# A change to a kernel

A Trainium2 kernel in raw Bass. Each change is traced through the code before it is run; then its result is given, and at the end why.

## The inputs

From the reference program:

~~~python
D_MODEL = 1024
BATCH = 1
SEQ = 256
DEPTH = 1
D_MIX = D_MODEL
D_CONV = D_MIX // 2
CONV_GROUPS = 8
D_GLA = D_MIX - D_CONV
GLA_HEADS = 4
HEAD_V = D_GLA // GLA_HEADS
HEAD_K = HEAD_V // 2
D_GLA_K = GLA_HEADS * HEAD_K
GATE_RANK = 16
GATE_NORMALIZER = 16.0
CHUNK = 64
D_FF = 2816
CONV_WIDTH = 3
EPS = 1e-6
SPLIT_SIZES = (D_CONV, D_CONV, D_CONV,
               D_GLA_K, D_GLA_K, D_GLA, D_GLA,
               GATE_RANK, GATE_RANK)
D_IN = sum(SPLIT_SIZES)
QBLK = 128
P_DIM = 256
MLA_HEADS = 8
Q_LORA = 256
KV_LORA = 128
NOPE_D = 64
ROPE_D = 32
V_D = 64
ROPE_THETA = 10000.0
ML_HEADS = 4
ML_HD = 128
ML_W = ML_HEADS * ML_HD
CONV_K = 4
MIX_W = MLA_HEADS * V_D + ML_W
IN_W = Q_LORA + KV_LORA + ROPE_D + ML_W + ML_W + ML_HEADS + ML_HEADS
N_GROUPS = 4
EXPERTS_PER_GROUP = 8
N_EXPERTS = N_GROUPS * EXPERTS_PER_GROUP
TOP_K = 2
D_EXPERT = 256
MOE_BLK = 128
_drawn_inputs = setup_inputs
def setup_inputs(seed=0):
    out = dict(first_inputs(seed))
    for name, value in second_inputs(seed + 1).items():
        if name != "x":
            out[name + "_2"] = value
    return out
def setup_inputs(seed=0):
    import zlib
    import numpy as np
    out = dict(_drawn_inputs(seed))
    spreads = {}
    factors = {'gate_bias_fwd': 2.871,
     'gate_bias_bwd': 2.804,
     'q_norm_g_2': 8.0,
     'kv_norm_g_2': 7.984,
     'conv_b_2': 3.882,
     'b_igate_2': 64.0,
     'mh_norm_g_2': 13.791,
     'ml_skip_2': 24.863,
     'b_router_group_2': 64.0,
     'b_router_expert_2': 42.057,
     'norm_ple_g_2': 64.0,
     'norm_ffn_g_2': 6.189}
    for name, (base, spread) in spreads.items():
        noise = np.random.default_rng([zlib.crc32(name.encode()), seed]).standard_normal(out[name].shape)
        drawn = base * np.exp(spread * noise) if base else spread * noise
        out[name] = jnp.asarray(drawn.astype(out[name].dtype))
    for name, factor in factors.items():
        out[name] = (out[name] * factor).astype(out[name].dtype)
    return out
~~~

## The kernel

This version passes the check below. Parts that the changes do not touch are left out, as marked.

~~~python
from contextlib import ExitStack
import numpy as np
import concourse.bass as bass
from concourse import mybir
F32 = mybir.dt.float32
F32R = mybir.dt.float32r
BF16 = mybir.dt.bfloat16
I32 = mybir.dt.int32
ALU = mybir.AluOpType
ACT = mybir.ActivationFunctionType
AX = mybir.AxisListType.X
P = 128
SEQ = 256
TB = SEQ // P
D = 1024
KD = D // P
# ... lines 17 to 19 left out
CH = 64
# ... lines 21 to 50 left out
def build(nc, a, out):
    with ExitStack() as ctx:
        sems = {}
        STEPS = {
# ... lines 55 to 61 stand in the diff
                         ("pw_done", 4), ("half_back", 1)),
            "act_mix1": (("lr_ready", 1), ("q_ready", 1), ("ln_ready", 1), ("k_ready", 1), ("v_ready", 2),
# ... lines 64 to 68 left out
                         ("floor_ready", 1), ("raw_ready", 3), ("wexp_ready", 1), ("raw_late", 3), ("wexp_late", 3),
                         ("mv_ready", 2), ("e_ready", 6), ("pT_ready", 1), ("ple_turned", 2)),
# ... lines 71 to 84 stand in the diff
                          ("pw_ready", 4)),
        }
        shared = {}
        for group, steps in STEPS.items():
            base = 0
            for step, count in steps:
                shared[step] = (group, base)
                base += count
        def at(name, n):
            return n + shared[name][1] if name in shared else n
        def sig(name):
            name = shared[name][0] if name in shared else name
            if name not in sems:
                sems[name] = ctx.enter_context(nc.semaphore(name))
            return sems[name]
        def sb(name, shape, dt=F32):
            return ctx.enter_context(nc.sbuf_tensor(name, shape, dt))
        ps = ctx.enter_context(nc.psum_tensor("ps", [P, 8, 512], F32))
        x_tok = sb("x_tok", [P, TB, D])
        hh_at = -(-nc.sbuf_base // 32) * 32
        hh = sb("hh", [P, 2 * TB * D])
        hn = hh[:, 0:TB * D].rearrange("p (b d) -> p b d", b=TB)
        hT = hh[:, TB * D:2 * TB * D].rearrange("p (k t) -> p k t", k=KD)
# ... lines 108 to 124 left out
        stat = sb("stat", [P, 64])
        small = sb("small", [P, 48])
        cw = sb("cw", [P, 132])[:]
        arena_at = -(-nc.sbuf_base // 32) * 32
        NAR = 19072 - (arena_at // 4 + 19072) % 8
        arena = sb("arena", [P, NAR])
# ... lines 131 to 133 left out
        def rounded(name, base, word, n):
            return nc.alloc_sbuf_tensor_at(name, [P, n], F32R, offset=base + 4 * word).ap()
# ... lines 136 to 140 left out
        off = [0]
        def take(n):
            o = off[0]
            off[0] += n
            assert off[0] <= NAR, off
            return arena[:, o:o + n]
        def v3(t, a_):
            return t.rearrange("p (a b) -> p a b", a=a_)
# ... lines 149 to 182 left out
        h1 = [v3(rounded("h1_high", junk_at, 0, 2 * D), KD), v3(rounded("h1_low", hh_at, 0, 2 * D), KD)]
        y1 = [v3(rounded("y1_high", arena_at, NAR - UNIT, 2 * D), KD), v3(rounded("y1_low", hh_at, 2 * D, 2 * D), KD)]
        off[0] = 0
        iot0 = take(SEQ + CAP + 1)
        iot = iot0[:, 1:]
        ustrict = take(P)
# ... lines 189 to 192 left out
        quarter = v3(take(32), 2)
        pos = take(2)
        off[0] += -off[0] % 8
# ... lines 196 to 204 stand in the diff
        PTOK = off[0] - 512
        frow3 = tmpP.rearrange("p a b c -> p (a b c)")[0:44, 0:3 * P].rearrange("r (t c) -> r t c", t=3)
        FRONT = NAR - 4 * UNIT
        assert off[0] <= FRONT
        off[0] = FRONT
# ... lines 210 to 213 left out
        KEEP = off[0]
        assert (arena_at // 4 + KEEP) % 8 == 0
        w_up_parts = rounded("w_up_parts", arena_at, KEEP, 8192).rearrange("p (c part k n) -> p c part k n", c=4, part=2, k=KD)
        w_up_hl = [w_up_parts[:, :, part] for part in range(2)]
        uact_hl = [v4(t, 2, 2) for t in split_pair("uact", arena_at, KEEP + 8192, 1024)]
        hT_hl = [v3(t, KD) for t in split_pair("hT", W_at, 0, 2048)]
# ... lines 220 to 222 left out
        off[0] = KEEP
        csq = take(256)
        nmax, rsum = (v3(take(16), TB) for _ in range(2))
        off[0] += 16
        off[0] += 208
# ... lines 228 to 237 left out
        kTa = v3(take(2048), A_HEADS)
        assert off[0] <= KEEP + UNIT
# ... lines 240 to 246 stand in the diff
        off[0] = KEEP + 2 * UNIT
        szT = v3(take(1024), 4)
# ... lines 249 to 251 left out
        assert off[0] <= NAR
        off[0] = FRONT
        qTa = v3(take(2048), A_HEADS)
        v2 = v4(take(TB * A_HEADS * (VD + 1)), TB, A_HEADS)
        gat = v3(take(3 * 256), 3)
        assert off[0] <= KEEP
# ... lines 258 to 262 left out
        SA = ((0, 0, 4, 4), (1, 0, 2, 6), (1, 2, 2, 7), (0, 4, 4, 5), (1, 4, 2, 0), (1, 6, 2, 1))
        ST = ((0, 0, 2), (0, 2, 2), (1, 0, 4), (0, 4, 2), (0, 6, 2), (1, 4, 4))
        ST_BANK = (3, 7, 0, 1, 3, 7)
        PV = ((0, 0, 4), (0, 1, 5), (1, 0, 6), (1, 1, 7))
# ... lines 267 to 285 left out
        off[0] = ROUTE
# ... lines 287 to 339 left out
        def par_c(name, i, n=1):
            c = col[name] + i
            return par[:, c:c + n]
# ... lines 343 to 384 left out
        OUT_PARTS = ((0, 0, 512, 5), (1, 0, 512, 7), (0, 512, 1024, 4), (1, 512, 768, 6), (1, 768, 1024, 0))
# ... lines 386 to 405 left out
        KV_AT = (((5, 0), (1, 0), (5, 256)), ((0, 0), (6, 0), (0, 256)))
# ... lines 407 to 410 left out
        def _(sp):
# ... lines 412 to 523 left out
            for b, half, name, count in ((0, 1, "out_half", 1), (0, 0, "out_half", 2), (1, 0, "out_ready", 1), (1, 1, "out_half", 3)):
                sp.wait_ge(sig(name), count)
                o = slice(512 * half, 512 * half + 512)
                sp.dma_start(out[0, b * P:(b + 1) * P, o], hn[:, b, o]).then_inc(sig("stored"), 16)
            sp.wait_ge(sig("stored"), 64)
        @block.gpsimd
        def _(pool):
# ... lines 531 to 542 left out
            pool.affine_select(out=mask2[:, 0, :], in_=mask2[:, 0, :], compare_op=ALU.is_ge, fill=0.0, base=0,
                               pattern=[[1, P]], channel_multiplier=-1).then_inc(sig("mask_cut"), 1)
            pool.affine_select(out=mask2[:, 1, :], in_=mask2[:, 1, :], compare_op=ALU.is_ge, fill=0.0, base=0,
                               pattern=[[-1, P]], channel_multiplier=1).then_inc(sig("mask_cut"), 1)
            pool.wait_ge(sig("mask_cut"), 2)
            pool.affine_select(out=mask2[:, :, 0:CH], in_=mask2[:, :, 0:CH], compare_op=ALU.is_ge, fill=0.0,
                               base=CH - 1, pattern=[[0, 2], [0, CH]], channel_multiplier=-1).then_inc(sig("mask_cut"), 1)
            pool.affine_select(out=mask2[:, :, CH:P], in_=mask2[:, :, CH:P], compare_op=ALU.is_ge, fill=0.0,
                               base=-CH, pattern=[[0, 2], [0, CH]], channel_multiplier=1).then_inc(sig("mask_cut"), 1)
            pool.wait_ge(sig("dense_high"), 1)
            pool.tensor_tensor(piece(panel_hl(0)[1], 0, 0), piece(panel(0), 0, 0),
                               piece(panel_hl(0)[0], 0, 0).bitcast(F32), ALU.subtract).then_inc(sig("q_low"), 1)
# ... lines 555 to 561 stand in the diff
            for i in range(ROPE // 2):
                inv = float(np.float32(1.0) / np.float32(np.float32(THETA) ** (np.float32(2 * i) / np.float32(ROPE))))
                pool.memset(invf[:, i:i + 1], inv).then_inc(sig("cleared2"), 1)
                n += 1
                pool.wait_ge(sig("cleared2"), n)
# ... lines 567 to 585 stand in the diff
            pool.memset(mrow[0:1, P:3 * P], NEG).then_inc(sig("mask_built"), 1)
            pool.wait_ge(sig("down_high"), 2 * (NPAIR - 1) + 1)
            pool.tensor_tensor(last_dn[1][0], DN[0][:, 0], last_dn[0][0].bitcast(F32), ALU.subtract).then_inc(sig("last_low"), 1)
            pool.wait_ge(sig("last_low"), at("last_low", 1))
            pool.wait_ge(sig("mlp_done"), 1)
            pool.memset(xmT[:, :, 0:3], 0.0).then_inc(sig("edges_ready"), 1)
# ... lines 592 to 598 stand in the diff
                o = (slice(None), slice(2 * q, 2 * q + 2))
                pool.wait_ge(sig("dense_high"), 32 + 8 + n + 1)
                pool.tensor_tensor(wo_low[h][o], PAN[4 + h][o], wo_part(h, q).bitcast(F32), ALU.subtract).then_inc(sig("dense_rest"), 1)
# ... lines 602 to 610 left out
            pool.tensor_tensor(xcT[:], xcT[:], par_c("ml_skip_2", 0, 4).unsqueeze(2).broadcast_to([P, 4, SEQ]), ALU.mult)                .then_inc(sig("gates_folded"), 1)
            pool.tensor_tensor(szT[:], szT[:], par_c("mh_norm_g_2", 0, 4).unsqueeze(2).broadcast_to([P, 4, SEQ]), ALU.mult)                .then_inc(sig("gates_folded"), 1)
# ... lines 613 to 622 left out
            for b in range(TB):
                pool.wait_ge(sig("std_ready"), 2 * 4 + b + 1)
                pool.tensor_scalar(stat[:, 16 + b:17 + b], stat[:, 16 + b:17 + b], EPS, None, ALU.add).then_inc(sig("step_clear"), 1)
                pool.wait_ge(sig("step_clear"), 4 + b)
                pool.tensor_tensor(stat[:, 18 + b:19 + b], stat[:, 16 + b:17 + b], minus_half, ALU.pow).then_inc(sig("rple_ready"), 1)
            for b in range(TB):
                pool.wait_ge(sig("sum_ready"), b + 1)
                pool.tensor_tensor(stat[:, 22 + b:23 + b], small[:, 38 + b:39 + b], minus_half, ALU.pow).then_inc(sig("ms_ready"), 1)
        @block.scalar
        def _(act):
# ... lines 633 to 650 left out
            def hand_over(r, b):
                n = 2 * r + b
                for h in range(2):
# ... lines 654 to 657 left out
                    act.activation(junk[:, 512 * h:512 * h + 512], ps[:, 4 + 2 * b + h, :], ACT.Square, scale=D ** -0.5,
                                   accum_out=stat[:, 60 + h:61 + h]).then_inc(sig("ysq_ready"), 1)
                if n == 3:
                    act.wait_ge(sig("am_done"), at("am_done", 1))
# ... lines 662 to 664 left out
                act.activation(stat[:, 42 + 4 * r + b:43 + 4 * r + b], stat[:, 40 + 4 * r + b:41 + 4 * r + b], ACT.Sqrt,
                               bias=stat[:, 61:62]).then_inc(sig("ystd_ready"), 1)
                c = 4 * (r + 1) + b
                for h in range(2):
                    act.wait_ge(sig("xh_ready"), 2 * n + h + 1)
                    act.activation(junk[:, 512 * h:512 * h + 512], x_tok[:, b, 512 * h:512 * h + 512], ACT.Square, scale=D ** -0.5,
                                   accum_out=stat[:, 62 + h:63 + h]).then_inc(sig("xhsq_ready"), 1)
                act.wait_ge(sig("xms_ready"), n + 1)
                act.wait_ge(sig("xhsq_ready"), 2 * n + 2)
                act.activation(stat[:, c + 2:c + 3], stat[:, c:c + 1], ACT.Sqrt, bias=stat[:, 63:64]).then_inc(sig("std_ready"), 1)
                act.wait_ge(sig("rstd_ready"), n + 1)
                act.mul(hn[:, b, 512:D], x_tok[:, b, 512:D], stat[:, c + 2:c + 3]).then_inc(sig("hn_half"), 1)
            def round_h(j):
                b, h = divmod(j, 2)
                act.wait_ge(sig("hT_ready"), 4 + j + 1)
                o = (slice(None), slice(4 * h, 4 * h + 4), slice(b * P, b * P + P))
                act.copy(hT_hl[0][o], hT[o]).then_inc(sig("hT_high"), 1)
# ... lines 682 to 911 left out
            def exp_scores(n):
                b, h, heads, bank = SA[n]
# ... lines 914 to 999 left out
            def turned_ple(j):
                b, h = divmod(j, 2)
                act.wait_ge(sig("hT_done"), 4 * 4 + TURN_ORDER.index(j) + 1)
# ... lines 1003 to 1006 left out
            def round_hp(j):
                b, h = divmod(j, 2)
                o = (slice(None), slice(4 * h, 4 * h + 4), slice(b * P, b * P + P))
                if j % 2:
                    act.wait_ge(sig("hT_ready"), 4 * 4 - 1 + TURN_ORDER.index(j) + 1)
                else:
                    act.wait_ge(sig("ple_turned"), at("ple_turned", j // 2 + 1))
                act.copy(hpT[0][o], hT[o]).then_inc(sig("y1_high"), 1)
            def gated(n):
                b, lo, hi, bank = OUT_PARTS[n]
                act.wait_ge(sig("rple_ready"), b + 1)
                act.wait_ge(sig("pg_done"), n + 1)
                act.activation(sgate[:, b, lo:hi], ps[:, bank, 0:hi - lo], ACT.Sigmoid, scale=stat[:, 18 + b:19 + b]).then_inc(sig("sgate_ready"), 1)
# ... lines 1020 to 1025 left out
            def squares_ple(b):
# ... lines 1027 to 1029 left out
                act.activation((junk[:], hn[:, 0, :])[b], x_tok[:, b, :], ACT.Square, scale=D ** -0.5,
                               accum_out=stat[:, 16 + b:17 + b]).then_inc(sig("std_ready"), 1)
            def scaled(b, half):
# ... lines 1033 to 1035 left out
                act.activation(hn[o], hn[o], ACT.Copy, scale=stat[:, 22 + b:23 + b]).then_inc(sig("out_half"), 1)
# ... lines 1037 to 1039 left out
            act.copy(x_tok[:, 1, 0:512], ps[:, 6, :]).then_inc(sig("xs_ready"), 1)
# ... lines 1041 to 1068 left out
        def _(dve):
# ... lines 1070 to 1073 left out
            def normed(b):
                std = stat[:, 2 + b:3 + b]
                dve.wait_ge(sig("std_ready"), b + 1)
                link(dve.reciprocal(std, std))
                dve.tensor_scalar(hn[:, b, :], x_tok[:, b, :], std, None, ALU.mult).then_inc(sig("hn_ready"), 1)
# ... lines 1079 to 1082 left out
            for j in range(4):
                b, h = divmod(j, 2)
                dve.wait_ge(sig("hT_done"), j + 1)
                dve.tensor_tensor(hT[:, 4 * h:4 * h + 4, b * P:(b + 1) * P], ps[:, j, :].rearrange("p (k t) -> p k t", k=4),
                                  par_c("norm_mix_pre", 4 * h, 4).unsqueeze(2).broadcast_to([P, 4, P]),
# ... lines 1088 to 1094 stand in the diff
            def hand_over(r, gain):
                dve.wait_ge(sig("gbc_landed"), 16 * (r + 1))
                for b in range(TB):
                    n = 2 * r + b
                    dve.wait_ge(sig("y_done"), n + 1)
                    for h in (1, 0):
                        if h == 0:
                            dve.wait_ge(sig("ysq_ready"), 2 * n + 1)
                            dve.tensor_scalar(stat[:, 40 + 4 * r + b:41 + 4 * r + b], stat[:, 60:61], EPS, None,
                                              ALU.add).then_inc(sig("yms_ready"), 1)
# ... lines 1105 to 1111 stand in the diff
                    link(dve.reciprocal(ry, ry))
                    dve.wait_ge(sig("yg_ready"), 2 * n + 2)
                    for h in range(2):
                        o = (slice(None), b, slice(512 * h, 512 * h + 512))
                        dve.scalar_tensor_tensor(x_tok[o], hn[o], ry, x_tok[o], ALU.mult, ALU.add).then_inc(sig("xh_ready"), 1)
# ... lines 1117 to 1119 left out
                    dve.wait_ge(sig("xhsq_ready"), 2 * n + 1)
                    dve.tensor_scalar(stat[:, c:c + 1], stat[:, 62:63], EPS, None, ALU.add).then_inc(sig("xms_ready"), 1)
# ... lines 1122 to 1129 stand in the diff
                        for j in (2 * b, 2 * b + 1):
                            lower_h(j)
                if r == 1:
                    turn_out(r + 1, gain, 2)
                    turn_out(r + 1, gain, 3)
            def lower_h(j):
# ... lines 1136 to 1138 left out
                dve.tensor_tensor(hT_hl[1][o], hT[o], hT_hl[0][o].bitcast(F32), ALU.subtract).then_inc(sig("hT_low"), 1)
            for j in range(4):
# ... lines 1141 to 1143 left out
                dve.tensor_tensor(h1[1][o], hT[o], h1[0][o].bitcast(F32), ALU.subtract).then_inc(sig("h1_low"), 1)
            def remainder(n, chunks=range(4)):
                for c in chunks:
                    dve.wait_ge(sig("dense_high"), 4 * n + c + 1)
                    dve.tensor_tensor(piece(panel_hl(n)[1], n, c), piece(panel(n), n, c),
                                      piece(panel_hl(n)[0], n, c).bitcast(F32), ALU.subtract).then_inc(sig("dense_low"), 1)
# ... lines 1150 to 1159 left out
            for d, name in enumerate(("gate_bias_fwd", "gate_bias_bwd")):
                dve.wait_ge(sig("pre_done"), at("pre_done", d + 1))
                dve.tensor_tensor(v3(zz[:, d, :], 2), v3(ps[:, 4 + d, :], 2),
                                  par_c(name, 0, 2).unsqueeze(2).broadcast_to([P, 2, SEQ]), ALU.add).then_inc(sig("z_ready"), 1)
# ... lines 1164 to 1173 left out
            dve.tensor_tensor(v3(tmp[:, 0, :], 8), totf[:, 0:8].unsqueeze(2).broadcast_to([P, 8, CH]),
                              v3(cum[:, 0, :], 8), ALU.subtract).then_inc(sig("rest_half"), 1)
            link(dve.tensor_tensor(tmp[:, 1, :], cum[:, 1, :], la[:, 1, :], ALU.subtract))
            dve.tensor_tensor(v3(cum[:, 1, :], 8), totf[:, 8:16].unsqueeze(2).broadcast_to([P, 8, CH]),
                              v3(tmp[:, 1, :], 8), ALU.subtract).then_inc(sig("cum_ready"), 1)
# ... lines 1179 to 1205 left out
            for k in range(3):
                dve.wait_ge(sig("kv_done"), at("kv_done", 3))
                for d in range(2):
                    bank, o = KV_AT[d][k]
# ... lines 1210 to 1253 left out
            for b in range(TB):
                o = (slice(None), slice(4, 8), slice(b * P, b * P + P))
                dve.wait_ge(sig("y1_high"), b + 2)
                dve.tensor_tensor(y1[1][o], yT[o], y1[0][o].bitcast(F32), ALU.subtract).then_inc(sig("y1_low"), 1)
            remainder(7, (2, 3))
            def split_up(p, q, chunks=range(4)):
                for c in chunks:
                    i, g = divmod(c, 2)
                    dve.wait_ge(sig("up_high"), p * 4 + c + 1)
                    dve.tensor_tensor(w_up_hl[1][:, c], U[q][:, :, g, i * P:(i + 1) * P],
                                      w_up_hl[0][:, c].bitcast(F32), ALU.subtract).then_inc(sig("up_low"), 1)
            split_up(0, 0)
            hand_over(0, "norm_ffn_pre")
            def conv_mlp(p, q, h, more=True):
# ... lines 1268 to 1285 left out
                def lower_down(i):
                    dve.wait_ge(sig("down_high"), p * 2 + i + 1)
                    dve.tensor_tensor(w_dn_hl[1][:, i], DN[q][:, i], w_dn_hl[0][:, i].bitcast(F32),
                                      ALU.subtract).then_inc(sig("down_low"), 1)
# ... lines 1290 to 1313 left out
            for i in range(2):
# ... lines 1315 to 1327 left out
                if i == 0:
                    dve.wait_ge(sig("down_high"), p * 2 + 2)
                    dve.tensor_tensor(last_dn[1][1], DN[0][:, 1], last_dn[0][1].bitcast(F32), ALU.subtract).then_inc(sig("down_low"), 1)
                dve.wait_ge(sig("uact_ready"), p + 2 + i)
                dve.wait_ge(sig("uact_high"), p + 1 + i)
                dve.tensor_tensor(uact_hl[1][:, 0, i], uact[0][:, i], uact_hl[0][:, 0, i].bitcast(F32), ALU.subtract)\
                   .then_inc(sig("uact_low"), 1)
            hand_over(1, "norm_mix_g_2")
            for j in range(4):
# ... lines 1337 to 1339 left out
                dve.tensor_tensor(h1[1][o], hT[o], h1[0][o].bitcast(F32), ALU.subtract).then_inc(sig("hT_low"), 1)
            def lower_xm(c):
                o = (slice(None), slice(None), slice(c * P, c * P + P))
                dve.wait_ge(sig("dense_high"), 32 + c + 1)
# ... lines 1344 to 1350 stand in the diff
            MAGIC = 12582912.0
            LIM = 3.1415925
            each = quarter.unsqueeze(1).broadcast_to([P, TB, 2, ROPE // 2])
            link(dve.tensor_copy(ptk, pos.bitcast(I32)))
            link(dve.tensor_tensor(ang, ptk.unsqueeze(2).unsqueeze(3).broadcast_to([P, TB, 2, ROPE // 2]),
                                   invf.unsqueeze(1).unsqueeze(1).broadcast_to([P, TB, 2, ROPE // 2]), ALU.mult))
            link(dve.scalar_tensor_tensor(turns, ang, float(1 / TWO_PI), each, ALU.mult, ALU.add))
            link(dve.tensor_scalar(turns, turns, MAGIC, MAGIC, ALU.add, ALU.subtract))
# ... lines 1359 to 1361 left out
            link(dve.tensor_scalar(arg, arg, LIM, -LIM, ALU.min, ALU.max))
# ... lines 1363 to 1369 stand in the diff
            lower_xm(3)
            dve.wait_ge(sig("cstd_ready"), at("cstd_ready", 1))
            link(dve.reciprocal(stat[:, 48:52], stat[:, 48:52]))
            for b in range(TB):
                for n, o in ((QL, 0), (KVL, QL)):
                    c = 48 + 2 * b + (o > 0)
                    dve.tensor_scalar(cn[:, b, o:o + n], ps[:, 2 + b, o:o + n], stat[:, c:c + 1], None,
                                      ALU.mult).then_inc(sig("cn_ready"), 1)
# ... lines 1378 to 1380 left out
            sin, cos = (sc[:, :, n:n + 1, :].broadcast_to([P] + half) for n in range(2))
# ... lines 1382 to 1384 left out
            for n, op in ((0, ALU.subtract), (1, ALU.add)):
                dve.tensor_tensor(krt.rearrange("p b (d n c) -> p b d n c", d=2, n=2)[:, :, :, n, :],
                                  kro[0][:, :, n:n + 1, :].broadcast_to([P] + half),
                                  kro[1][:, :, n:n + 1, :].broadcast_to([P] + half), op).then_inc(sig("gk_ready"), 1)
            tq = trig.rearrange("p b (d n c) -> p b d n c", d=2, n=2)
            dve.tensor_scalar(tq[:, :, 0], cos, A_SCALE, None, ALU.mult).then_inc(sig("gk_ready"), 1)
# ... lines 1391 to 1394 left out
            ins.then_inc(sig("gk_ready"), 1)
            dve.wait_ge(sig("gln_ready"), at("gln_ready", 1))
            dve.scalar_tensor_tensor(ift[:, :, 4:8], ift[:, :, 4:8], 0.0, flog, ALU.min, ALU.subtract).then_inc(sig("flog_ready"), 1)
            def lower_z(c):
                o = (slice(None), slice(None), slice(c * P, c * P + P))
                dve.wait_ge(sig("dense_high"), 32 + 4 + c + 1)
                dve.tensor_tensor(z_low[o], PAN[1][o], proj_high[:, c].bitcast(F32), ALU.subtract).then_inc(sig("dense_rest"), 1)
            lower_z(0)
            lower_z(1)
            gi, gz, gb = (gat[0:4, n, :] for n in range(3))
            for b in range(TB):
                dve.wait_ge(sig("cT_done"), at("cT_done", b + 1))
                dve.tensor_tensor(cT[:, :, b * P:(b + 1) * P], v3(ps[:, b, 0:384], 3),
                                  par_c("q_norm_g_2", 0, 3).unsqueeze(2).broadcast_to([P, 3, P]), ALU.mult)\
                   .then_inc(sig("cT_ready"), 1)
# ... lines 1410 to 1412 left out
            link(dve.tensor_tensor_scan(gb, onesr[0:4], gz, 0.0, ALU.mult, ALU.add))
# ... lines 1414 to 1419 stand in the diff
                raw, high, low = latent_piece(j)
                dve.wait_ge(sig("lat_high"), at("lat_high", j + 1))
                dve.tensor_tensor(low, raw, high.bitcast(F32), ALU.subtract).then_inc(sig("lat_low"), 1)
            def conv2(h, tap_done, done):
                dve.wait_ge(sig(tap_done), at(tap_done, h % 2 + 1))
                for tap in range(1, 4):
                    ins = dve.scalar_tensor_tensor(xcT[:, h, :], xmT[:, h, tap:tap + 256], par_c("conv_w_2", 4 * tap + h), xcT[:, h, :],
# ... lines 1427 to 1436 left out
            dve.wait_ge(sig("edges_ready"), 1)
# ... lines 1438 to 1441 left out
            dve.tensor_copy(ufl, ps[:, 6, 8:16]).then_inc(sig("ucol_ready"), 1)
# ... lines 1443 to 1477 left out
            def divide(h):
# ... lines 1479 to 1487 left out
                dve.tensor_tensor(hmt.rearrange("p b (h e) -> p b h e", h=4)[:, :, h, :], nd[:, :, 0:128],
                                  den.unsqueeze(2).broadcast_to([P, 2, P]), ALU.mult).then_inc(sig("hm_ready"), 1)
# ... lines 1490 to 1494 left out
            def attended(n):
                b, hq, bank = PV[n]
# ... lines 1497 to 1500 left out
                dve.tensor_tensor(v3(otok[:, b, 256 * hq:256 * hq + 256], 4), o[:, :, 0:VD],
                                  r.unsqueeze(2).broadcast_to([P, 4, VD]), ALU.mult).then_inc(sig("o_ready"), 1)
            def lower_out(n, k, b, src):
                o = (slice(None), slice(k, k + 4), slice(b * P, b * P + P))
                dve.wait_ge(sig("y1_high"), 3 + n + 1)
                dve.tensor_tensor(h1[1][o], src, h1[0][o].bitcast(F32), ALU.subtract).then_inc(sig("y1_low"), 1)
# ... lines 1507 to 1622 left out
            def lower_slots(half, n):
                bank, name = ((3, "ypa_ready"), (2, "ypb_ready"))[half]
# ... lines 1625 to 1686 left out
            def lower_hp(j):
# ... lines 1688 to 1690 left out
                dve.tensor_tensor(hpT[1][o], hT[o], hpT[0][o].bitcast(F32), ALU.subtract).then_inc(sig("y1_low"), 1)
            def lower_gate(n):
# ... lines 1693 to 1695 left out
                dve.tensor_tensor(wpg_low[h][o], wpg[h][o], wpg_high[h][o].bitcast(F32), ALU.subtract).then_inc(sig("dense_rest"), 1)
            def turned_ple(j):
                b, h = divmod(j, 2)
                dve.wait_ge(sig("hT_done"), 4 * 4 + TURN_ORDER.index(j) + 1)
                dve.tensor_tensor(hT[:, 4 * h:4 * h + 4, b * P:(b + 1) * P], v3(ps[:, TURN_BANK[j], :], 4),
                                  par_c("norm_ple_g_2", 4 * h, 4).unsqueeze(2).broadcast_to([P, 4, P]),
                                  ALU.mult).then_inc(sig("hT_ready"), 1)
            dve.wait_ge(sig("half_back"), at("half_back", rounds))
            for b in range(TB):
                dve.tensor_copy(x_tok[:, b, 512:D], ps[:, 5 + 2 * b, :]).then_inc(sig("x_ready"), 1)
# ... lines 1706 to 1709 left out
            dve.tensor_copy(x_tok[:, 0, 0:512], ps[:, 4, :]).then_inc(sig("x_ready"), 1)
# ... lines 1711 to 1724 left out
            def finished(n):
# ... lines 1726 to 1729 left out
                dve.tensor_tensor(x_tok[o], x_tok[o], sgate[o], ALU.add).then_inc(sig("xo_ready"), 1)
            def weighted(n):
# ... lines 1732 to 1734 left out
                dve.tensor_tensor(hn[o], x_tok[o], gbc[:, lo:hi], ALU.mult).then_inc(sig("weight_ready"), 1)
# ... lines 1736 to 1750 left out
            dve.tensor_scalar(hn[:, 1, 0:512], hn[:, 1, 0:512], stat[:, 23:24], None, ALU.mult).then_inc(sig("out_ready"), 1)
        @block.tensor
        def _(pe):
            def keep_busy(bank, n):
                for _ in range(n):
                    pe.matmul(ps[:, bank, :], zb[:, 0:P], zb[:], start=True, stop=True, skip_group_check=True)
            pe.wait_ge(sig("cleared"), 5)
            keep_busy(4, 6)
            pe.wait_ge(sig("ident_ready"), 1)
            pe.wait_ge(sig("rows_landed"), 16)
            pe.transpose(ps[:, 7, 0:NROW], prow[0:NROW, :], ident[0:NROW, 0:NROW]).then_inc(sig("par_done"), 1)
            keep_busy(4, 6)
# ... lines 1763 to 1774 stand in the diff
                pe.matmul(o, lhs[0], rhs[0], start=first, stop=False, skip_group_check=True)
                pe.matmul(o, lhs[0], rhs[1], start=False, stop=False, skip_group_check=True)
                return pe.matmul(o, lhs[1], rhs[0], start=False, stop=last_k, skip_group_check=True)
            def project_T(n, tile, bank, signal):
                for i in range(2):
                    pe.wait_ge(sig("dense_low"), 4 * n + tile + i + 1)
                    o = slice((tile + i) * P, (tile + i + 1) * P)
                    for k in range(KD):
                        w = [t[:, tile + i, k, :] if n == 0 else t[:, k, o] for t in panel_hl(n)]
                        last = product(ps[:, bank, 256 * i:256 * i + 256], w,
                                       [t[:, k, :] for t in h1], k == 0, k == KD - 1)
                last.then_inc(sig(signal), 1)
            for j in range(4):
                b, h = divmod(j, 2)
                pe.wait_ge(sig("hn_ready"), b + 1)
                for k in range(4):
                    last = pe.transpose(ps[:, j, k * P:(k + 1) * P], hn[:, b, (4 * h + k) * P:(4 * h + k + 1) * P], ident[:])
                last.then_inc(sig("hT_done"), 1)
# ... lines 1793 to 1798 left out
            for b in range(TB):
                for k in range(KD):
                    if k % 4 == 0:
                        pe.wait_ge(sig("hT_ready"), 2 * b + k // 4 + 1)
# ... lines 1803 to 1850 left out
            for k in range(3):
                for d in range(2):
                    c = (k, 3 - k)[d]
                    b, r = c // 2, 64 * (c % 2)
                    bank, o = KV_AT[d][k]
# ... lines 1856 to 1991 left out
            def down_last(b, i):
                pe.wait_ge(sig("uact_low"), NPAIR + i)
                if i == 0:
                    pe.wait_ge(sig("last_low"), at("last_low", 1))
# ... lines 1996 to 2013 left out
            last.then_inc(sig("am_done"), 1)
            pe.wait_ge(sig("y_done"), 4)
# ... lines 2016 to 2035 stand in the diff
                    for i in range(2):
                        c = 2 * h + i
                        pe.wait_ge(sig(ready), base + c + 1)
# ... lines 2039 to 2045 left out
            tiles(xm_low, (6, 7), "dense_low", 32, ("xm_done", "xm_done"), 0, compressed_done)
            pe.wait_ge(sig("cn_ready"), at("cn_ready", 4))
            for b in range(TB):
                for k in range(3):
                    last = pe.transpose(ps[:, b, k * P:(k + 1) * P], cn[:, b, k * P:(k + 1) * P], ident[:])
                last.then_inc(sig("cT_done"), 1)
            pe.wait_ge(sig("gk_ready"), at("gk_ready", 4))
# ... lines 2053 to 2058 left out
                    last = pe.transpose(ps[0:4, 5, 256 * n + b * P:256 * n + (b + 1) * P], ift[:, b, 4 * n:4 * n + 4], ident[:])
            last.then_inc(sig("turned_done"), 1)
# ... lines 2061 to 2068 stand in the diff
                pe.wait_ge(sig("gates_ready"), at("gates_ready", 1))
                pe.wait_ge(sig("xm_ready"), at("xm_ready", 2))
                for n, row in ((0, 0), (1, 2)):
                    for b in range(TB):
                        o = 8 * n + 4 * b
                        last = pe.transpose(ps[:, 6, o:o + 4], gat[0:4, row, b * P:(b + 1) * P], ident[0:4, 0:4])
                last.then_inc(sig("gT_done"), 1)
                spread_max(0)
            tiles(z_low, (2, 3), "dense_rest", 0, ("z2_done", "z2_late"), 2, turn_gates)
# ... lines 2078 to 2080 left out
            pe.wait_ge(sig("ct_low"), at("ct_low", 1))
            for hp in range(4):
                if hp % 2 == 0:
                    pe.wait_ge(sig("lat_low"), at("lat_low", hp // 2 + 1))
# ... lines 2085 to 2092 left out
            pe.wait_ge(sig("lat_low"), at("lat_low", 3))
            for i in range(2):
                pe.wait_ge(sig(("ucol_ready", "gi_ready")[i]), at(("ucol_ready", "gi_ready")[i], 1))
# ... lines 2096 to 2117 left out
            def scores(n):
                b, h, heads, bank = SA[n]
# ... lines 2120 to 2169 left out
            def attend(n):
                b, hq, bank = PV[n]
# ... lines 2172 to 2343 left out
            def down_half(n, g, j, fs=range(2)):
                half, bank = ((1, 2), (0, 3))[j]
# ... lines 2346 to 2489 left out
~~~

## The check

Each version is built for the chip and then run in the instruction-level simulator with its race detector on. The run must end, and the outputs must be finite and agree with the reference within bounds. A version can fail by a data race, a semaphore race, a deadlock, NaN or inf, wrong values, a read of memory that it has not written, or a refusal by the build. The simulator fills memory that was never written with NaN and refuses most reads of bytes that still belong to an earlier tile.

## Change 1, to the kernel above

~~~diff
--- before.py
+++ after.py
@@ -55,7 +55,7 @@
             "pe_mix1": (("par_done", 1), ("turned_par", 1), ("lr_done", 1), ("q_done", 1), ("pre_done", 2), ("k_done", 1), ("v_done", 2), ("gc_done", 2),
                         ("scores_done", 4), ("kot_done", 2), ("gv_done", 2), ("kv_done", 3), ("gb_done", 2),
                         ("o_done", 2), ("go_done", 2), ("onT_done", 2), ("u_done", 3), ("u_turned", 1)),
-            "pe_mix2": (("am_done", 1), ("c_done", 2), ("xm_done", 2), ("cT_done", 2), ("turned_done", 1), ("z2_done", 1),
+            "pe_mix2": (("am_done", 1), ("turn_first", 1), ("c_first", 1), ("turn_next", 1), ("c_done", 1), ("xm_done", 2), ("cT_done", 2), ("turned_done", 1), ("z2_done", 1),
                         ("gT_done", 1), ("negM_done", 1), ("z2_late", 1), ("negM_late", 1), ("qa_done", 4), ("ka_done", 2), ("v2_done", 2),
                         ("mq_done", 2), ("sa_done", 3), ("sa_late", 3), ("mv_done", 2)),
             "pe_route": (("oT_done", 2), ("hmT_done", 2), ("pT_done", 1), ("y2_done", 1), ("y2_half", 1), ("y2_late", 1), ("logits_done", 2), ("rank_done", 1),
@@ -71,14 +71,14 @@
             "dve_mix1": (("params_out", 3), ("z_ready", 2), ("rest_half", 1), ("cum_ready", 1), ("qk_ready", 6), ("PT_ready", 4),
                          ("m_ready", 2), ("conv_a", 9), ("ya_ready", 1), ("oms_ready", 1), ("on_ready", 2),
                          ("yb_ready", 2)),
-            "dve_mix2": (("gz_ready", 2), ("cn_ready", 4), ("gk_ready", 4), ("cT_ready", 2),
-                         ("gates_ready", 1), ("ct_low", 1), ("lat_low", 3), ("conv2_done", 2), ("ucol_ready", 1),
+            "dve_mix2": (("hn_first", 1), ("hT_first", 2), ("gz_ready", 2), ("cn_ready", 4), ("gk_ready", 4), ("cT_ready", 2),
+                         ("gates_ready", 1), ("split_high", 1), ("split_low", 1), ("ct_low", 1), ("lat_low", 3), ("conv2_done", 2), ("ucol_ready", 1),
                          ("conv2_late", 2), ("qr_ready", 2), ("qr_late", 2),
                          ("max_ready", 6)),
             "landed_root": (("q0_landed", 16), ("uq_landed", 32)),
             "landed_root2": (("q1_landed", 16), ("wqk_landed", 16), ("wm_landed", 16)),
             "pool_root": (("q_low", 1),),
-            "pool_low": (("const2", 5), ("last_low", 1)),
+            "pool_low": (("const2", 9), ("last_low", 1)),
             "landed_late": (("xm_landed", 16), ("last_landed", 16)),
             "landed_later": (("zw_landed", 16), ("gate_landed", 16)),
             "dve_route": (("hmn_ready", 8), ("ym_ready", 2), ("sel_ready", 2), ("msub_ready", 1), ("first_count", 1), ("gsub_ready", 1),
@@ -196,9 +196,11 @@
         cwp = [take(12) for _ in range(2)]
         bns = v3(take(48), 8)
         ROUTE = off[0]
-        sel4 = v3(take(512), 4)
+        sel4 = v3(rounded("sel4", arena_at, off[0], 512), 4)
+        off[0] += 512
         cmask = take(256)
         onesr = take(256)
+        picked = v3(arena[:, ROUTE + 512:ROUTE + 1024], 4)
         off[0] += 144
         counts = take(P).bitcast(BF16)
         ptok = v3(take(512), 2)
@@ -240,7 +242,10 @@
         off[0] = KEEP + UNIT
         cT = v3(take(768), 3)
         xmT = v3(take(4 * 259), 4)
-        off[0] += 512
+        off[0] += 4
+        assert (arena_at // 4 + off[0]) % 8 == 0
+        maxima = rounded("maxima", arena_at, off[0], 256)
+        off[0] += 508
         am = v3(take(512), M_HEADS)
         vext = take(2 * 4 * 129).rearrange("p (b h e) -> p b h e", b=2, h=4)
         assert off[0] <= KEEP + 2 * UNIT
@@ -555,7 +560,7 @@
             pool.wait_ge(sig("q_low"), 1)
             pool.wait_ge(sig("x_ready"), 2)
             n = 0
-            for t, v in ((sel4, 0.0), (cmask, 0.0), (ustrict, 1.0), (onesr[0:4], 1.0), (quarter[:, 0, :], 0.0), (quarter[:, 1, :], 0.25)):
+            for t, v in ((sel4.bitcast(F32), 0.0), (picked, 0.0), (ustrict, 1.0), (quarter[:, 0, :], 0.0), (quarter[:, 1, :], 0.25)):
                 pool.memset(t, v).then_inc(sig("cleared2"), 1)
                 n += 1
                 pool.wait_ge(sig("cleared2"), n)
@@ -567,19 +572,26 @@
             pool.iota(iot0, pattern=[[1, SEQ + CAP + 1]], base=0, channel_multiplier=0,
                       allow_small_or_imprecise_dtypes=True).then_inc(sig("cleared2"), 1)
             pool.wait_ge(sig("cleared2"), n + 1)
-            pool.affine_select(out=sel4[0:4], in_=sel4[0:4], compare_op=ALU.not_equal, fill=-1.0, base=0,
+            pool.affine_select(out=picked[0:4], in_=picked[0:4], compare_op=ALU.not_equal, fill=-1.0, base=0,
                                pattern=[[-1, 4], [0, P]], channel_multiplier=1).then_inc(sig("const2"), 1)
             pool.wait_ge(sig("const2"), 1)
+            pool.tensor_copy(sel4[0:4], picked[0:4]).then_inc(sig("const2"), 1)
+            pool.tensor_copy(sel4[32:36], picked[0:4]).then_inc(sig("const2"), 1)
+            pool.wait_ge(sig("const2"), 3)
+            pool.memset(cmask, 0.0).then_inc(sig("const2"), 1)
+            pool.wait_ge(sig("const2"), 4)
+            pool.memset(onesr[0:4], 1.0).then_inc(sig("const2"), 1)
+            pool.wait_ge(sig("const2"), 5)
             pool.affine_select(out=cmask[:, 0:P], in_=cmask[:, 0:P], compare_op=ALU.is_ge, fill=NEG, base=0,
                                pattern=[[1, P]], channel_multiplier=-1).then_inc(sig("const2"), 1)
-            pool.wait_ge(sig("const2"), 2)
+            pool.wait_ge(sig("const2"), 6)
             pool.affine_select(out=ustrict, in_=ustrict, compare_op=ALU.is_gt, fill=0.0, base=0,
                                pattern=[[1, P]], channel_multiplier=-1).then_inc(sig("const2"), 1)
-            pool.wait_ge(sig("const2"), 3)
+            pool.wait_ge(sig("const2"), 7)
             pool.tensor_copy(counts[:, 0:P], ustrict).then_inc(sig("const2"), 1)
-            pool.wait_ge(sig("const2"), 4)
+            pool.wait_ge(sig("const2"), 8)
             pool.memset(counts[:, P:2 * P], 1.0).then_inc(sig("const2"), 1)
-            pool.wait_ge(sig("const2"), 5)
+            pool.wait_ge(sig("const2"), 9)
             pool.wait_ge(sig("up_low"), (NPAIR - 1) * 4)
             pool.memset(mrow[0:1, 0:CH], 1.0).then_inc(sig("mask_built"), 1)
             pool.memset(mrow[0:1, CH:P], 0.0).then_inc(sig("mask_built"), 1)
@@ -592,7 +604,8 @@
             pool.wait_ge(sig("edges_ready"), 1)
             pool.memset(vext[:, :, :, 128:129], 1.0).then_inc(sig("edges_ready"), 1)
             pool.memset(v2[:, :, :, VD:VD + 1], 1.0).then_inc(sig("edges_ready"), 1)
-            pool.wait_ge(sig("edges_ready"), 3)
+            pool.memset(maxima.bitcast(F32), 0.0).then_inc(sig("edges_ready"), 1)
+            pool.wait_ge(sig("edges_ready"), 4)
             pool.wait_ge(sig("conv2_late"), at("conv2_late", 2))
             def lower_wo(n):
                 h, q = WO_PARTS[n]
@@ -1088,7 +1101,15 @@
                                   ALU.mult).then_inc(sig("hT_ready"), 1)
             def turn_out(r, gain, j):
                 b, h = divmod(j, 2)
-                bank = (j, j + 2 * b)[r == 2]
+                bank = (j, (0, 1 + 4 * b)[h])[r == 2]
+                if r == 2 and h == 0:
+                    dve.wait_ge(sig(("turn_first", "turn_next")[b]), at(("turn_first", "turn_next")[b], 1))
+                    dve.tensor_tensor(hT[:, 0:2, b * P:(b + 1) * P], v3(ps[:, bank, 0:256], 2),
+                                      par_c(gain, 0, 2).unsqueeze(2).broadcast_to([P, 2, P]), ALU.mult).then_inc(sig("hT_first"), 1)
+                    dve.wait_ge(sig("hT_done"), 4 * r + j + 1)
+                    dve.tensor_tensor(hT[:, 2:4, b * P:(b + 1) * P], v3(ps[:, 4, 256:512], 2),
+                                      par_c(gain, 2, 2).unsqueeze(2).broadcast_to([P, 2, P]), ALU.mult).then_inc(sig("hT_ready"), 1)
+                    return
                 dve.wait_ge(sig("hT_done"), 4 * r + j + 1)
                 dve.tensor_tensor(hT[:, 4 * h:4 * h + 4, b * P:(b + 1) * P], v3(ps[:, bank, :], 4),
                                   par_c(gain, 4 * h, 4).unsqueeze(2).broadcast_to([P, 4, P]), ALU.mult).then_inc(sig("hT_ready"), 1)
@@ -1105,7 +1126,6 @@
                         dve.tensor_tensor(hn[:, b, 512 * h:512 * h + 512], ps[:, 4 + 2 * b + h, :], gbc[:, 512 * h:512 * h + 512],
                                           ALU.mult).then_inc(sig("yg_ready"), 1)
                         if h == 1 and b == 1 and r == 1:
-                            turn_out(r + 1, gain, 0)
                             turn_out(r + 1, gain, 1)
                     ry = stat[:, 42 + 4 * r + b:43 + 4 * r + b]
                     dve.wait_ge(sig("ystd_ready"), n + 1)
@@ -1122,8 +1142,15 @@
                     dve.wait_ge(sig("std_ready"), 2 * (r + 1) + b + 1)
                     dve.reciprocal(stat[:, c + 2:c + 3], stat[:, c + 2:c + 3]).then_inc(sig("rstd_ready"), 1)
                     dve.wait_ge(sig("rstd_ready"), n + 1)
-                    dve.tensor_scalar(hn[:, b, 0:512], x_tok[:, b, 0:512], stat[:, c + 2:c + 3], None,
-                                      ALU.mult).then_inc(sig("hn_ready"), 1)
+                    if n == 2:
+                        dve.tensor_scalar(hn[:, 0, 0:256], x_tok[:, 0, 0:256], stat[:, c + 2:c + 3], None,
+                                          ALU.mult).then_inc(sig("hn_first"), 1)
+                        dve.tensor_scalar(hn[:, 0, 256:512], x_tok[:, 0, 256:512], stat[:, c + 2:c + 3], None,
+                                          ALU.mult).then_inc(sig("hn_ready"), 1)
+                        turn_out(r + 1, gain, 0)
+                    else:
+                        dve.tensor_scalar(hn[:, b, 0:512], x_tok[:, b, 0:512], stat[:, c + 2:c + 3], None,
+                                          ALU.mult).then_inc(sig("hn_ready"), 1)
                     if r == 0:
                         for j in (2 * b, 2 * b + 1):
                             turn_out(r + 1, gain, j)
@@ -1344,7 +1371,7 @@
                 dve.tensor_tensor(xm_low[o], PAN[0][o], proj_high[:, c].bitcast(F32), ALU.subtract).then_inc(sig("dense_low"), 1)
             lower_xm(0)
             dve.wait_ge(sig("small_landed"), 16 * 8)
-            dve.wait_ge(sig("const2"), 3)
+            dve.wait_ge(sig("const2"), 7)
             TWO_PI = 2 * np.pi
             HI = 6.28125
             LO = float(TWO_PI - HI)
@@ -1363,7 +1390,7 @@
             dve.sem_inc(sig("ang_ready"), 1)
             lower_xm(1)
             for b in range(TB):
-                dve.wait_ge(sig("c_done"), at("c_done", b + 1))
+                dve.wait_ge(sig(("c_first", "c_done")[b]), at(("c_first", "c_done")[b], 1))
                 dve.tensor_tensor(ift[:, b, :], ps[:, 2 + b, QL + KVL + ROPE:QL + KVL + ROPE + 8], bif,
                                   ALU.add).then_inc(sig("gz_ready"), 1)
             lower_xm(2)
@@ -1414,6 +1441,10 @@
             link(dve.tensor_tensor(gi, gi, gb, ALU.subtract))
             link(dve.tensor_tensor_scan(gz, onesr[0:4], gi, 0.0, ALU.mult, ALU.max))
             dve.tensor_tensor(gb, gb, gz, ALU.add).then_inc(sig("gates_ready"), 1)
+            dve.wait_ge(sig("edges_ready"), 4)
+            dve.tensor_copy(maxima[0:4], gz).then_inc(sig("split_high"), 1)
+            dve.wait_ge(sig("split_high"), at("split_high", 1))
+            dve.tensor_tensor(maxima[32:36], gz, maxima[0:4].bitcast(F32), ALU.subtract).then_inc(sig("split_low"), 1)
             dve.wait_ge(sig("ct_high"), at("ct_high", 1))
             dve.tensor_tensor(cT_hl[1], cT, cT_hl[0].bitcast(F32), ALU.subtract).then_inc(sig("ct_low"), 1)
             for j in range(3):
@@ -1763,12 +1794,18 @@
             def turn_h(r, b, halves=range(2)):
                 for h in halves:
                     j = 2 * b + h
-                    bank = (j, j + 2 * b)[r == 2]
-                    if h == 0:
+                    bank = (j, (0, 1 + 4 * b)[h])[r == 2]
+                    if h == 1:
+                        pe.wait_ge(sig("hn_half"), 2 * (r - 1) + b + 1)
+                    elif r == 2 and b == 0:
+                        pe.wait_ge(sig("hn_first"), at("hn_first", 1))
+                    else:
                         pe.wait_ge(sig("hn_ready"), 2 * r + b + 1)
-                    else:
-                        pe.wait_ge(sig("hn_half"), 2 * (r - 1) + b + 1)
                     for k in range(4):
+                        if r == 2 and h == 0 and k == 2:
+                            last.then_inc(sig(("turn_first", "turn_next")[b]), 1)
+                            pe.wait_ge(sig("hn_ready"), 2 * r + b + 1)
+                            bank = 4
                         last = pe.transpose(ps[:, bank, k * P:(k + 1) * P], hn[:, b, (4 * h + k) * P:(4 * h + k + 1) * P], ident[:])
                     last.then_inc(sig("hT_done"), 1)
             def product(o, lhs, rhs, first, last_k):
@@ -2016,20 +2053,21 @@
             pe.sem_inc(sig("mlp_done"), 2)
             pe.wait_ge(sig("a2_landed"), 16)
             turn_h(2, 0)
-            keep_busy(2, 1)
             for b in range(TB):
                 for k in range(KD):
-                    if k % 4 == 0:
+                    if k == 0:
+                        pe.wait_ge(sig("hT_first"), at("hT_first", b + 1))
+                    elif k % 2 == 0 and k < 6:
                         pe.wait_ge(sig("hT_ready"), 4 * 2 + 2 * b + k // 4 + 1)
                     if b == 1 and k == 0:
                         pe.wait_ge(sig("am_ready"), at("am_ready", 1))
                     last = pe.matmul(ps[:, 2 + b, 0:424], hT[:, k, b * P:(b + 1) * P], wA[:, k, :],
                                      start=(k == 0), stop=(k == KD - 1))
-                    if b == 0 and k >= 6:
-                        turn_h(2, 1, (k - 6,))
-                last.then_inc(sig("c_done"), 1)
+                last.then_inc(sig(("c_first", "c_done")[b]), 1)
+                if b == 0:
+                    turn_h(2, 1)
             def compressed_done():
-                pe.wait_ge(sig("c_done"), at("c_done", 2))
+                pe.wait_ge(sig("c_done"), at("c_done", 1))
                 pe.sem_inc(sig("a2_used"), 1)
             def tiles(low, banks, ready, base, signals, behind, between):
                 for h in range(2):
@@ -2061,8 +2099,9 @@
             def spread_max(n):
                 if n == 1:
                     pe.wait_ge(sig("krope_spread"), at("krope_spread", 2))
+                pe.wait_ge(sig("split_low"), at("split_low", 1))
                 for i in range(2):
-                    last = pe.matmul(ps[:, (7, 4)[n], 256 * i:256 * i + 256], sel4[0:4, 2 * n + i, :], gat[0:4, 1, :],
+                    last = pe.matmul(ps[:, (7, 4)[n], 256 * i:256 * i + 256], sel4[0:36, 2 * n + i, :], maxima[0:36, :],
                                      start=True, stop=True)
                 last.then_inc(sig(("negM_done", "negM_late")[n]), 1)
             def turn_gates():
~~~

### Trace

1. The hunks in order.
   - Step tables: `pe_mix2` becomes `am_done, turn_first, c_first, turn_next, c_done(1)`. `dve_mix2` gains `hn_first, hT_first(2)` in front, and `split_high, split_low` after `gates_ready`. `const2` goes from 5 to 9.
   - `sel4` becomes an F32R tensor at `ROUTE`, and `picked` aliases words ROUTE+512..1024.
   - `maxima`, 256 F32R words, goes into the 512-word gap after `xmT`.
   - Pool constants: the memset list shrinks, copies are added, and `cmask` and `onesr` are set late.
   - Pool edges: a `maxima` memset, and the wait rises from 3 to 4.
   - DVE `turn_out`: for r=2, h=0 it works in two halves, banks 0 and 4.
   - DVE `hand_over`: `turn_out(…, 0)` moves into n=2, and `hn` is written in two pieces there.
   - DVE waits: `const2` 7, `c_first`/`c_done`, and the split of `gz`.
   - PE: `turn_h` banks and waits, the c loop without `keep_busy`, and `spread_max` over 36 partitions.

2. Offsets. `ROUTE` follows the 8-word rounding plus 24 + 48 = 72 words, so it stays on 32 bytes with `arena_at`. `sel4` takes 512, `cmask` 256 and `onesr` 256, so `picked` covers exactly `cmask` plus `onesr`. For `maxima`: 768 + 4·259 + 4 = 1808 = 8·226, and the assert holds if UNIT is a multiple of 8. 4 + 508 = 512 as before, so `am` does not move.

3. Does `picked` survive until it has been copied, and are `cmask` and `onesr` clean afterwards? The memsets each wait on `cleared2`. The affine_select gives `const2` 1 and is waited. The copies to `sel4[0:4]` and `sel4[32:36]` make 3, and `wait_ge(sig("const2"), 3)` precedes `memset(cmask, 0.0)` (4), then `onesr` (5), cmask select (6), ustrict (7), copy (8), memset (9). The total equals the table. The read of partitions 0..3 after the select is behind a wait. Each start partition, 0 or 32, is a quadrant start. DVE's `const2` 7 covers `onesr`, `cmask` and `ustrict`. `last_low` gets its new base through `at`. Other readers of `const2` or `cleared2`, if there are any, are in left-out lines.

4. `picked` is zeroed on all 128 partitions, where `onesr` was set on 4 only. Does some early buffer sit under partitions 4..127 there? The printed allocation gives those words to `onesr` alone; an alias in omitted lines cannot be seen. The neighbouring `cmask` words were already written on every partition at this point.

5. PE/DVE dialogue, b=0. DVE at n=2 writes `hn[:,0,0:256]` (`hn_first`), then 256:512 (`hn_ready` 5), then enters `turn_out(2, gain, 0)`. PE in `turn_h(2,0)` waits `hn_first`, transposes k=0,1 into bank 0 columns 0:256, and increments `turn_first` on k=1. It waits `hn_ready` 2·2+0+1 = 5, sets bank 4, and writes k=2,3 at 256:512 (`hT_done` 9). DVE reads bank 0 while PE writes bank 4, so no bank is shared at once. DVE then reads `ps[:, 4, 256:512]` after 9 and gives `hT_ready` 9. PE's h=1 waits `hn_half` 3 and writes bank 1 (`hT_done` 10).

6. Is bank 4 free? It held y for b=0, h=0. ACT's Square and DVE's `yg` product read it. DVE's `yg_ready` wait of 2n+2 and the statistics from both squares precede `hn_first`, so both reads are complete. Bank 5, used for b=1 h=1, held y of b=0 h=1 and is covered alike.

7. Could DVE blocking inside n=2 deadlock? PE must finish the b=1 down product first (`y_done` 4), and that needs `uact_low` and `last_low`, both ahead of `hand_over(1, …)`. ACT's `hn_half` 3 needs `rstd_ready` 3, incremented before the turn. ACT's n=3 waits on `am_done`, from PE ahead of the turn. `a2_landed` depends on the sp queue, left out; PE waited on it before `turn_h(2, 0)` in the old code also, though DVE had by then got one step further. The printed lines show no cycle.

8. c loop. b=0: k=0 waits `hT_first` 1, k=2 `hT_ready` 8+0+0+1 = 9, k=4 waits 10. DVE gives 10 in `turn_out(…, 1)` at n=3 after the h=1 product, which needs only `y_done` 4 and `hT_done` 10. `c_first` follows, then `turn_h(2,1)`: `hn_ready` 6 into bank 0 (its readers finished, since PE waited `hT_first` 1), bank 4 (read closed by `hT_ready` 9), bank 5 after `hn_half` 4. b=1: k=0 `hT_first` 2, k=2 11, k=4 12. DVE produces 11 and 12 in the two calls after the loop. c goes to banks 2 and 3, disjoint from 0, 4, 5. The removed `keep_busy(2, 1)` carried no increment.

9. Shared counts. PE increments in program order: am_done 1, turn_first 2, c_first 3, turn_next 4, c_done 5, matching the table. DVE: hn_first 1, hT_first 2 and 3, then gz. `compressed_done` now uses `at("c_done", 1)` = 5, and DVE's ift reads wait 3 and 5. An unprinted `at("c_done", 2)` would mean 6, a later event; none is printed.

10. `maxima`. Pool zeroes all rows after `edges_ready` 1, itself behind `mlp_done`, so the old up-weights there are finished with. DVE waits `edges_ready` 4, which only the last memset completes. It copies `gz` to rows 0..3, waits `split_high`, and subtracts into rows 32..35. Both SBUF inputs start in quadrant 0, so the hang rule for two inputs in different quadrants does not apply. `gz` itself is finished under `link`. Pool reaches the memset before its `conv2_late` wait, so there is no cycle with the later DVE work.

11. `spread_max`. PE waits `split_low`, then multiplies `sel4[0:36]` by `maxima[0:36]`, both F32R, 128 columns by 256, into 256-column halves of bank 7 or 4. Rows 4..31 are zero in both, written by memset through F32 views, so no NaN enters. Rows 0..3 and 32..35 give −high − low, so the value of `gz` returns at nearly full precision. The order `sel4` → `const2` 7 → DVE → `split_low` → PE covers the constants. The doubt left is whether the builder accepts F32R operands whose zeros were stored through an F32 view; zero needs no rounding, the nonzero rows come from F32R writes, and the Trainium skill does not say more.

12. WAR on `maxima` for `spread_max(1)`: no printed write follows `split_low`, and its words lie between `xmT` and `am`, separate from both.

13. Weighing. No printed line gives a fault. The riskiest new access is the bank 4 transpose over the old y tile, closed by the `yg_ready` and square waits before `hn_first`. The remaining risk sits in left-out waits on `c_done` or `const2`, in aliases, and in the F32 view memsets. The forecast is that the version passes.

Verdict before the run: it passes the check (chance of passing: 76 in 100).

### Result

The version passed the check. It also gave the right result on a Trainium2 chip.

## Why change 1 passed

A near version failed with a data race:

~~~text
PsumBankConflict: PSUM bank conflict (core 0): DVE READ(ps) and the earlier PE WRITE(ps) both use PSUM bank 0, partitions 0-31, and nothing orders them: the earlier instruction is PE instruction #2096 and engine DVE is only synchronized with PE instructions through #2094.
Prior Instruction I-5228 :  PE Matmult out=[dt.float32@ps_set+384:[[4096, 128], [1, 128]]] in=[dt.float32@ident_set:[[128, 128], [1, 128]], dt.float32@hh_set+384:[[4096, 128], [1, 128]]] start_tensor_calc=True stop_tensor_calc=True is_transpose=True tile_size=(128, 128) tile_position=(0, 0)  update:S[hT_done]++1
[cut]
~~~

From that version to this one (the hunks that bear on the fault; 4 others are left out):

~~~diff
--- before.py
+++ after.py
@@ -1102,11 +1102,11 @@
             def turn_out(r, gain, j):
                 b, h = divmod(j, 2)
-                bank = (j, j + 2 * b)[r == 2]
+                bank = (j, (0, 1 + 4 * b)[h])[r == 2]
                 if r == 2 and h == 0:
-                    dve.wait_ge(sig("turn_first"), at("turn_first", b + 1))
+                    dve.wait_ge(sig(("turn_first", "turn_next")[b]), at(("turn_first", "turn_next")[b], 1))
                     dve.tensor_tensor(hT[:, 0:2, b * P:(b + 1) * P], v3(ps[:, bank, 0:256], 2),
                                       par_c(gain, 0, 2).unsqueeze(2).broadcast_to([P, 2, P]), ALU.mult).then_inc(sig("hT_first"), 1)
                     dve.wait_ge(sig("hT_done"), 4 * r + j + 1)
-                    dve.tensor_tensor(hT[:, 2:4, b * P:(b + 1) * P], v3(ps[:, bank, 256:512], 2),
+                    dve.tensor_tensor(hT[:, 2:4, b * P:(b + 1) * P], v3(ps[:, 4, 256:512], 2),
                                       par_c(gain, 2, 2).unsqueeze(2).broadcast_to([P, 2, P]), ALU.mult).then_inc(sig("hT_ready"), 1)
                     return
@@ -1795,5 +1795,5 @@
                 for h in halves:
                     j = 2 * b + h
-                    bank = (j, j + 2 * b)[r == 2]
+                    bank = (j, (0, 1 + 4 * b)[h])[r == 2]
                     if h == 1:
                         pe.wait_ge(sig("hn_half"), 2 * (r - 1) + b + 1)
@@ -1804,6 +1804,7 @@
                     for k in range(4):
                         if r == 2 and h == 0 and k == 2:
-                            last.then_inc(sig("turn_first"), 1)
+                            last.then_inc(sig(("turn_first", "turn_next")[b]), 1)
                             pe.wait_ge(sig("hn_ready"), 2 * r + b + 1)
+                            bank = 4
                         last = pe.transpose(ps[:, bank, k * P:(k + 1) * P], hn[:, b, (4 * h + k) * P:(4 * h + k + 1) * P], ident[:])
                     last.then_inc(sig("hT_done"), 1)
~~~

The likeliest break was the overlap of DVE's first-half read with PE's second-half transposes. In `turn_h`, `turn_first` is incremented on the k=1 transpose, and k=2,3 follow after `hn_ready` 5. DVE meanwhile reads `ps[:, bank, 0:256]`, ordered only after k=1. The new line `bank = 4` sends k=2,3 elsewhere, and `turn_out` reads them as `ps[:, 4, 256:512]` after `hT_done` 9.

The near version lacked that line. Its message names PE #2096, a transpose to `ps_set+384` (bank 0, k=3) from `hh_set+384`, the b=0 half, updating `hT_done`; DVE was synchronized only through #2094, which fits k=1. The columns are disjoint, yet the bank and quadrant are shared. The PSUM skill page gives that rule: TensorE writes and VectorE accesses must be kept apart by bank × quadrant, not by address. The message applies it.

The map `(0, 1 + 4 * b)[h]` puts k=0,1 of b=1 in bank 0. PE reuses bank 0 after `hT_first` and bank 4 after `hT_ready` 9, so both earlier DVE reads are over. The passing version ran right on a chip; no chip run of the near version is shown.

The trace in hindsight. The forecast was right. Step 5 decided it: "DVE reads bank 0 while PE writes bank 4" is the difference the near version lacked; step 8 closed the reuse of both banks.

Step 7 says `uact_low` and `last_low` are "both ahead of `hand_over(1, …)`". Only `uact_low` is in that DVE stream; `last_low` comes from Pool, which waits on `up_low` and `down_high` first, and no printed line makes it wait for `hand_over(1, …)`.

Step 6's claim about both squares, step 10's about old up-weights and step 4's about aliases rest partly on left-out lines. The pass settles, for the check, the doubts on left-out `c_done` and `const2` waits and on F32R operands zeroed through F32 views.

To carry over. When a PE group of transposes is split so that VectorE may read the first part early, check that the later PE writes go to another PSUM bank or wait until that read is done; disjoint columns of one bank and quadrant still collide when nothing orders the two.
